# A change to a kernel

A Trainium2 kernel in raw Bass. Each change is traced through the code before it is run; then its result is given, and at the end why.

## The inputs

From the reference program:

~~~python
D_MODEL = 1024
BATCH = 1
SEQ = 1024
DEPTH = 2
N_A_LAYERS = DEPTH // 2
N_B_LAYERS = DEPTH - N_A_LAYERS
CHUNK = 128
SGU_WIDTH = D_MODEL
SGU_GROUPS = 8
SGU_GROUP_DIM = SGU_WIDTH // SGU_GROUPS
HEAD_DIM = 64
N_Q_HEADS = D_MODEL // HEAD_DIM
N_KV_HEADS = 4
Q_PER_KV = N_Q_HEADS // N_KV_HEADS
WINDOW = 128
BLOCK = WINDOW
D_FF = ((8 * D_MODEL // 3 + 255) // 256) * 256
CONV_WIDTH = 3
EPS = 1e-6
kernel_name = "yoco_gmlp_swa_sink_convffn"
_drawn_inputs = setup_inputs
def setup_inputs(seed: int = 0) -> dict:
    key = jax.random.key(seed)
    ks = jax.random.split(key, 20)
    def nrm(k, shape, scale):
        return jax.random.normal(k, shape, jnp.float32) * scale
    def gain(k, shape):
        return 1.0 + 0.1 * jax.random.normal(k, shape, jnp.float32)
    qd = N_Q_HEADS * HEAD_DIM
    return {
        "x": nrm(ks[0], (BATCH, SEQ, D_MODEL), 1.0),
        "a_norm": gain(ks[1], (N_A_LAYERS, D_MODEL)),
        "a_w_in": nrm(ks[2], (N_A_LAYERS, D_MODEL, 2 * SGU_WIDTH), D_MODEL ** -0.5),
        "a_v_norm": gain(ks[3], (N_A_LAYERS, SGU_WIDTH)),
        "a_w_s": nrm(ks[4], (N_A_LAYERS, SGU_GROUPS, CHUNK, CHUNK), CHUNK ** -0.5),
        "a_b_s": gain(ks[5], (N_A_LAYERS, SGU_GROUPS, CHUNK)),
        "a_w_out": nrm(ks[6], (N_A_LAYERS, SGU_WIDTH, D_MODEL), SGU_WIDTH ** -0.5),
        "f_norm": gain(ks[7], (DEPTH, D_MODEL)),
        "f_w_in": nrm(ks[8], (DEPTH, D_MODEL, 2 * D_FF), D_MODEL ** -0.5),
        "f_conv_w": nrm(ks[9], (DEPTH, CONV_WIDTH, 2 * D_FF), CONV_WIDTH ** -0.5),
        "f_conv_b": nrm(ks[10], (DEPTH, 2 * D_FF), 0.02),
        "f_w_out": nrm(ks[11], (DEPTH, D_FF, D_MODEL), D_FF ** -0.5),
        "kv_norm": gain(ks[12], (D_MODEL,)),
        "w_kv": nrm(ks[13], (D_MODEL, 2 * N_KV_HEADS * HEAD_DIM), D_MODEL ** -0.5),
        "k_norm": gain(ks[14], (HEAD_DIM,)),
        "b_norm": gain(ks[15], (N_B_LAYERS, D_MODEL)),
        "b_w_q": nrm(ks[16], (N_B_LAYERS, D_MODEL, qd), D_MODEL ** -0.5),
        "b_q_norm": gain(ks[17], (N_B_LAYERS, HEAD_DIM)),
        "b_sinks": nrm(ks[18], (N_B_LAYERS, N_Q_HEADS), 1.0),
        "b_w_o": nrm(ks[19], (N_B_LAYERS, qd, D_MODEL), qd ** -0.5),
    }
def setup_inputs(seed=0):
    import zlib
    import numpy as np
    out = dict(_drawn_inputs(seed))
    spreads = {}
    factors = {'f_conv_b': 3.245, 'k_norm': 3.597, 'b_norm': 3.514, 'b_q_norm': 3.514, 'b_sinks': 8.0}
    for name, (base, spread) in spreads.items():
        noise = np.random.default_rng([zlib.crc32(name.encode()), seed]).standard_normal(out[name].shape)
        drawn = base * np.exp(spread * noise) if base else spread * noise
        out[name] = __import__('jax').numpy.asarray(drawn.astype(out[name].dtype))
    for name, factor in factors.items():
        out[name] = (out[name] * factor).astype(out[name].dtype)
    return out
~~~

## The kernel

This version passes the check below. Parts that the changes do not touch are left out, as marked.

~~~python
from contextlib import ExitStack
import concourse.bass as bass
from concourse import mybir
P = 128
D = 1024
T = 1024
KT = D // P
NCH = T // P
HALF = T // 2
HD = 64
NKV = 4
QPK = 4
FF = 2816
FT = FF // P
PAIRS = FT // 2
HB = 1024
# ... lines 17 to 45 left out
SUB = 4 * P
# ... lines 47 to 52 left out
FW_IN = PLAIN_W + 7 * (QUADS - 2)
FW = FW_IN + STEPS
PROD_IN = PLAIN_P + 7 * (QUADS - 2)
PROD_F = PROD_IN + STEPS
COPIES = 8 + 2 * (QUADS - 2)
ADDS = 5 * (QUADS - 2)
# ... lines 59 to 67 left out
PLAIN_BANK = (((0, 1), (6, 7)), ((3, 4), (2, 1)))
PLAIN_AT = {(0, 0, 0): 1, (0, 1, 0): 2, (1, 0, 0): 3, (1, 1, 0): 4, (0, 0, 1): 5, (0, 1, 1): 6, (1, 0, 1): 7, (1, 1, 1): 8}
TOKENS_BESIDE = ((), (), (0,), (1,), (2,), (3,), (4, 5), (6, 7))
# ... lines 71 to 76 stand in the diff
OUT_TARGETS = (((0, 0, 1),), ((0, 0, 1),), ((1, 0, -1), (1, 4, 1)), ((1, 0, 1),), ((0, 4, 1),),
               ((0, 4, -1), (1, 4, -1)), ((1, 0, 1),))
OUT_ADDS = [(s, d, half, first + d, sign) for s in range(7) for d in range(4) for half, first, sign in OUT_TARGETS[s]]
# ... lines 80 to 84 left out
    return (T1, T3, T2, T4).index(t) * 4 + k + 1
def added(s, d):
    return max(i + 1 for i, a in enumerate(OUT_ADDS) if a[:2] == (s, d))
# ... lines 88 to 94 stand in the diff
    return m + 4 if m < TAIL - 1 else m + 3
def norm_at(norm):
    return norm // 2
# ... lines 98 to 100 left out
class Count:
    def __init__(self, start=0):
        self.start, self.n, self.i, self.stride, self.first = start, 0, None, 0, 0
    def add(self, k=1):
        self.n += k
        return self.now()
    def now(self, off=0):
        v = self.start + self.n + off
        return v if self.i is None else self.i * self.stride + v
    def some(self):
        return self.i is not None or self.start + self.n > 0
# ... lines 112 to 118 left out
def build(nc, x_t, w_av, w_au, w_ao, w_f_in, w_f_out, w_kv, w_q, w_o, w_s, b_s, params, c_dram, x_dram, out_t):
    ctx = ExitStack()
    with ctx:
        def sem(name):
            return ctx.enter_context(nc.semaphore(name))
        start = (nc.sbuf_base + 31) // 32 * 32
        plan = [0]
        ctx.enter_context(nc.sbuf_tensor("arena", [P, ARENA // 4], F32))
        def sb(name, shape, dt, at=None):
# ... lines 128 to 130 left out
            if at is not None:
# ... lines 132 to 136 left out
        xT = sb("xT", [P, 2, KT, HALF], F32)
# ... lines 138 to 141 left out
        nrm = sb("nrm", [P, 3, HB], F32)
        sqs = nrm[:, 1, :].rearrange("p (b t) -> p b t", b=2)
        acc = nrm[:, 2, :].rearrange("p (b t) -> p b t", b=2)
        w_at = plan[0]
        w_raw = sb("w_raw", [P, RING, HB], F32)
        raw_0 = sb("raw_0", [P, 4, SUB], F32, w_at)
        raw_1 = sb("raw_1", [P, 4, SUB], F32)
        fw_hi_2 = sb("fw_hi_2", [P, SUB], F32R)
        fw_lo_2 = sb("fw_lo_2", [P, SUB], F32R)
# ... lines 151 to 153 left out
        fw_hi_3 = sb("fw_hi_3", [P, 4, SUB], F32R, w_at)
        fw_lo_3 = sb("fw_lo_3", [P, 4, SUB], F32R)
# ... lines 156 to 164 left out
        blk_at = [at + 4 * 4 * HALF * n for n in range(14)]
        t_hi, t_lo, t_sum = {}, {}, {}
        for t, hi, lo in ((T1, 0, 12), (T4, 1, 13), (B22, 2, 5), (T2, 3, 6), (T3, 4, 7), (B11, 8, 10), (B21, 9, 11)):
            t_hi[t] = sb(f"t_hi_{t}", [P, 4, HALF], F32R, blk_at[hi])
            t_lo[t] = sb(f"t_lo_{t}", [P, 4, HALF], F32R, blk_at[lo])
            if t in (T1, T2, T3, T4):
                t_sum[t] = sb(f"t_sum_{t}", [P, 4, HALF], F32, blk_at[lo])
# ... lines 172 to 174 left out
        fw_hi_0 = sb("fw_hi_0", [P, 2, SUB], F32R, at + 14 * 4 * 4 * HALF)
        fw_lo_0 = sb("fw_lo_0", [P, 2, SUB], F32R)
        spare = plan[0]
        fw_hi_7 = sb("fw_hi_7", [P, SUB], F32R, spare)
        fw_lo_7 = sb("fw_lo_7", [P, SUB], F32R)
# ... lines 180 to 183 left out
        b11 = sb("b11", [P, PAIRS, HALF], F32, at)
        tail_hi_2 = sb("tail_hi_2", [P, SUB], F32R)
        b21 = sb("b21", [P, PAIRS, HALF], F32)
        b12 = sb("b12", [P, PAIRS, HALF], F32)
        a_sum = sb("a_sum", [P, PAIRS, SUB], F32)
        b22 = sb("b22", [P, PAIRS, HALF], F32)
        tail_hi = [sb(f"tail_hi_{n}", [P, SUB], F32R, at + (30 - 4 * n) * 1024) for n in range(2)] + [tail_hi_2]
        tail_lo = [sb(f"tail_lo_{n}", [P, SUB], F32R, at + (62 - 4 * n) * 1024) for n in range(3)]
# ... lines 192 to 194 left out
        raw = [raw_1, raw_0]
# ... lines 196 to 216 left out
        banks = ctx.enter_context(nc.psum_tensor("banks", [P, 8, HALF], F32))
        def flat(b0, n):
            return banks[:, b0:b0 + n, :].rearrange("p b t -> p (b t)")
        def z_part(q, r, h):
            return xT[:, 0, 4 * q + 2 * r + h, :]
# ... lines 222 to 225 left out
        def w_sum(n):
            return nrm[:, n // 2, n % 2 * SUB:(n % 2 + 1) * SUB]
        def weight(q, source):
            return raw[q][:, RAW[source], :] if source in RAW else w_sum(SUMS.index(source))
# ... lines 230 to 239 stand in the diff
        def t_f32(t, k):
            return t_sum[t][:, k, :]
        def twice(ap):
# ... lines 243 to 315 left out
        dve_step = sem("dve_step")
# ... lines 317 to 320 left out
        fw_ready = sem("fw_ready")
        prod_full = sem("prod_full")
        z_copied = sem("z_copied")
        z_added = sem("z_added")
        tap_first = sem("tap_first")
        taps_done = sem("taps_done")
# ... lines 327 to 333 stand in the diff
        token_summed = sem("token_summed")
        c_hi_done = sem("c_hi_done")
        c_ready = sem("c_ready")
# ... lines 337 to 344 left out
        block = ctx.enter_context(nc.Block())
        @block.sync
        def _(sp):
            use = [Count() for _ in range(RING)]
            def load(slot, src):
                n = use[slot]
                if n.some():
                    sp.wait_ge(w_ready[slot], n.now())
                sp.dma_start(w_raw[:, slot, :], src).then_inc(w_landed[slot], 16)
                n.add()
            sp.dma_start(par[:, :], params).then_inc(par_landed, 16)
            def x_load(half, *ks):
                tok = slice(half * HALF, (half + 1) * HALF)
                for k in ks:
                    sp.dma_start(xT[:, half, k, :], x_t[k * P:(k + 1) * P, tok]).then_inc(x_landed[half][k // 2], 16)
# ... lines 360 to 365 left out
            sp.dma_start(ug[:, 0, :], w_s).then_inc(ws_landed, 16)
            sp.dma_start(bs_bc[:, :, :].rearrange("p g t -> p (g t)"),
                         b_s.rearrange("(a n) -> a n", a=1).broadcast_to([P, HB])).then_inc(bs_landed, 16)
            def looped(first, trips, body, strides):
                with sp.Fori(first, first + trips) as i:
                    for c, st in zip(use, strides):
                        c.enter(i, st, first)
                    body(i)
                    for c in use:
                        c.leave(trips)
            def pairs(w, n):
                def body(i):
                    load(0, w[i * 2])
                    load(1, w[i * 2 + 1])
                looped(n[0], n[1], body, (1, 1))
# ... lines 381 to 383 left out
            def x_save(layer, half):
                for b in range(2):
                    sp.wait_ge(out_free[b], (BANKS_B if layer else BANKS_A) - (0 if half else KT // 2))
                sp.dma_start(x_dram[half].rearrange("p k t -> p (k t)"),
                             xT[:, half, :, :].rearrange("p k t -> p (k t)")).then_inc(x_saved[half], 16)
            def quad(q, src, splits=None):
                if splits is not None:
                    sp.wait_ge(fw_ready, splits)
                sp.dma_start(raw[q][:, :, :].rearrange("p b c -> p (b c)"), src).then_inc(raw_landed[q], 16)
# ... lines 393 to 396 left out
            def ffn(layer):
                w0, d0 = FW * layer - 6, FT * layer
                w2, p2 = FW * layer + FW_IN, PROD_F * layer + PROD_IN
                def store(i, r):
                    done = i * 2 + (d0 + 2 - r)
                    to = c_dram[bass.ds(i * 2 + (d0 + r), 1), :, :].rearrange("a p t -> (a p) t")
                    sp.wait_ge(c_done, done)
                    sp.dma_start(to, y_row(1, r)).then_inc(c_stored[r], 16)
# ... lines 405 to 416 stand in the diff
                    tile = d0 + kh * PAIRS
                    sp.dma_start(to[:, k0:k1, :], c_dram[tile + k0:tile + k1, :, half * HALF:(half + 1) * HALF]
                                 .rearrange("k p t -> p k t")).then_inc(b_landed[name][g], 16)
                def back(half, dh):
                    sp.dma_start(xT[:, half, 4 * dh:4 * dh + 4, :], x_dram[half][:, 4 * dh:4 * dh + 4, :]
                                 ).then_inc(x_back[half][dh], 16)
                def result(half, dt):
                    sp.wait_ge(f_added, f0 + final(half, dt))
                    sp.dma_start(out_t[dt * P:(dt + 1) * P, half * HALF:(half + 1) * HALF],
                                 xT[:, half, dt, :]).then_inc(out_stored, 16)
                base = layer * QUADS
                for s in range(RING):
                    sp.wait_ge(w_ready[s], use[s].now())
# ... lines 430 to 435 left out
                with sp.Fori(1, PAIRS - 1) as i:
                    quad(0, w_f_in[i * 2 + (base + 2)], i * 14 + (w0 + STEADY.index((0, "P3")) + 1))
                    store(i - 1, 1)
                    store(i - 1, 0)
# ... lines 440 to 446 stand in the diff
                sp.wait_ge(prod_full, p2 - 5)
                for r in range(2):
                    sp.wait_ge(c_stored[r], 16 * (PAIRS * layer + 8))
                tokens("b21", 0)
                sp.wait_ge(prod_full, p2 - 3)
# ... lines 452 to 505 stand in the diff
                            result(half, dt)
                    for dt in range(4):
                        result(1, dt)
            ffn(0)
            sp.wait_ge(fw_ready, FW)
# ... lines 511 to 516 left out
            sp.wait_ge(out_stored, 16 * 2 * KT)
        @block.gpsimd
        def _(pool):
# ... lines 520 to 537 left out
            def weight_sums(layer, i, q):
# ... lines 539 to 541 left out
                pool.wait_ge(fw_ready, i * 14 + (w0 + 7 * q - 2))
# ... lines 543 to 546 left out
                pool.wait_ge(fw_ready, i * 14 + (w0 + 7 * q))
# ... lines 548 to 557 left out
            def out_sums(layer):
                p2, w2 = PROD_F * layer + PROD_IN, FW * layer + FW_IN
                sums, s3s = 64 * layer, 32 * layer
                def block(g, b):
                    k0, k1 = TOKEN_GROUPS[g]
                    return w_f_out[layer * PAIRS + k0:layer * PAIRS + k1, :, b * SUB:(b + 1) * SUB].rearrange("k p c -> p k c")
                def tiles(to, g):
                    k0, k1 = TOKEN_GROUPS[g]
                    return to[:, k0:k1, :]
                pool.wait_ge(prod_full, p2 - 4)
# ... lines 568 to 573 stand in the diff
                    pool.wait_ge(fw_ready, w2 + 2 * PAIRS + TOKEN_GROUPS[g][1])
                    pool.wait_ge(a_summed[g], sums + 32)
                    nc.gpsimd.dma_start(tiles(a_sum, g), block(g, A11), accum_op=ALU.add).then_inc(a_summed[g], 16)
                def s3_second(g):
                    pool.wait_ge(s3_summed[g], s3s + 16)
                    nc.gpsimd.dma_start(tiles(b21, g), block(g, A21), accum_op=ALU.add).then_inc(s3_summed[g], 16)
                for g in range(3):
                    pool.wait_ge(token_summed, 4 * PAIRS * layer + 2 * PAIRS + TOKEN_GROUPS[g][1])
                    nc.gpsimd.dma_start(tiles(b21, g), block(g, A11)).then_inc(s3_summed[g], 16)
                    pool.wait_ge(fw_ready, w2 + 3 * PAIRS + TOKEN_GROUPS[g][1])
                    pool.wait_ge(a_summed[g], sums + 48)
                    nc.gpsimd.dma_start(tiles(a_sum, g), block(g, A12), accum_op=ALU.add).then_inc(a_summed[g], 16)
# ... lines 586 to 620 left out
            def v_lower(j, part):
                t = slice(4 * part, 4 * part + 4)
# ... lines 623 to 657 left out
        @block.scalar
        def _(act):
# ... lines 660 to 676 left out
            def loop(first, trips, counts, body):
                with act.Fori(first, first + trips) as i:
                    for c, st in counts:
                        c.enter(i, st, first)
                    body(i)
                    for c, st in counts:
                        c.leave(trips)
            def x_upper(half, k):
                act.wait_ge(x_landed[half][k // 2], 32)
                nc.scalar.activation(h_hi_a[:, k, half * HALF:(half + 1) * HALF], xT[:, half, k, :], ACT.Copy,
# ... lines 687 to 712 left out
            def rows_keep(half):
                act.wait_ge(r_full, half + 1)
                nc.scalar.activation(acc[:, half, :], banks[:, R_BANK[0][half], :], ACT.Copy).then_inc(rows_kept, 1)
            def v_gelu(s, cb):
                for n in range(NCH):
                    last = nc.scalar.activation(v_sb[:, n, cb * 256:(cb + 1) * 256],
                                                banks[:, 4 * s + n // 2, n % 2 * 256:(n % 2 + 1) * 256],
# ... lines 720 to 738 left out
            def vn_upper(n):
                act.wait_ge(vf_done, n)
                nc.scalar.activation(vn_hi[:, :, :], nrm[:, 0, :].rearrange("p (n c) -> p n c", c=P),
# ... lines 742 to 747 left out
            def mixed(g):
                act.wait_ge(mix_full, g_n.add())
                act.wait_ge(y_done, g_n.now())
                nc.scalar.activation(nrm[:, 1, :].rearrange("p (n t) -> p n t", t=P),
# ... lines 752 to 767 left out
            def y_upper(half, g):
                tok, n = slice(half * HALF, (half + 1) * HALF), slice(4 * half, 4 * half + 4)
# ... lines 770 to 818 left out
            def kv_upper(half, k):
                act.wait_ge(f_added, final(half, k))
                if half == 0 and k == 0:
                    act.wait_ge(c_ready, 5 * PAIRS)
                    act.wait_ge(fw_ready, FW_IN + TAIL)
                if half and k >= 5:
                    act.wait_ge(prod_full, PROD_F)
                nc.scalar.activation(h_hi_b[:, k, half * HALF:(half + 1) * HALF], xT[:, half, k, :],
                                     ACT.Copy).then_inc(h_hi_done, 1)
            def ffn(layer, norm):
                w0, p0, e0, m0 = FW * layer - 6, PROD_F * layer + 2, ADDS * layer - 10, COPIES * layer + 4
# ... lines 830 to 832 left out
                def upper(i, n, second=False):
                    q, p = STEADY[n % 14]
                    source = PRODUCTS[p][0]
                    if second and n < RING_F:
                        act.wait_ge(prod_full, PROD_F * layer + PRIOR[n])
                    else:
                        act.wait_ge(prod_full, i * 14 + (p0 + n - RING_F + 1))
# ... lines 840 to 844 left out
                def plain_copy(q, r, half):
                    act.wait_ge(prod_full, PROD_F * layer + 8 * half + (2 + 2 * q if half else 4 * q) + r + 3)
                    nc.scalar.activation(z_part(q, r, half), banks[:, PLAIN_BANK[q][half][r], :],
                                         ACT.Copy).then_inc(z_copied, 1)
                def copy(i, q, r, product):
                    act.wait_ge(prod_full, product)
                    act.wait_ge(taps_done, i * 4 + (k0 + 2 * q - 2 - r))
                    nc.scalar.activation(z_part(q, r, 0), banks[:, 3 * q, :], ACT.Copy).then_inc(z_copied, 1)
# ... lines 853 to 870 left out
                def body(i, more=True, second=False):
                    for q in range(2):
                        n = 7 * q
                        end = i * 14 + (p0 + n)
                        upper(i, n + 5, second)
                        tap(i - 1 + q, 1 - q, 0, q == 0 and second)
                        copy(i, q, 1, end + 1)
                        upper(i, n + 6, second)
                        if q == 0:
                            upper(i, 7)
                        elif more:
                            upper(i, 14)
                        if q:
                            silu(i, 1)
                        if second and q == 0:
                            silu(0, 1)
                            silu(0, 0)
                        copy(i, q, 0, end + 3)
                        for m in range(3):
                            if q == 0:
                                upper(i, 8 + m)
                            elif more:
                                upper(i, 15 + m)
                            elif m < 2:
                                out_upper(m)
                            else:
                                gated_upper(0)
                                gated_upper(1)
                            if q and m == 0:
                                silu(i, 0)
                        if q == 0:
                            upper(i, 11)
                        elif more:
                            upper(i, 18)
                        else:
                            out_upper(2)
                        tap(i, q, 1)
                w2 = FW * layer + FW_IN
                def out_upper(n):
# ... lines 910 to 912 left out
                    elif n == TAIL:
                        act.wait_ge(fw_ready, w2 + 5 * PAIRS + 3 + 1)
                    elif n >= TAIL + 3:
# ... lines 916 to 922 stand in the diff
                        act.wait_ge(a_summed[min(k // 4, 2)], 64 * layer + OUT_SUMMED[s])
                    nc.scalar.activation(out_slot(n)[0], out_weight(n), ACT.Copy).then_inc(fw_hi_done, 1)
                def gated_upper(n):
# ... lines 926 to 930 left out
                    if s in (0, 1, 6):
                        name = {0: "b21", 1: "b11", 6: "b22"}[s]
# ... lines 933 to 936 left out
                def out_phase():
# ... lines 938 to 941 left out
                    for m in range(1, STEPS):
# ... lines 943 to 945 left out
                        if n is not None and n < STEPS:
# ... lines 947 to 984 left out
                body(1, True, True)
                with act.Fori(2, PAIRS - 1) as i:
                    body(i)
                body(PAIRS - 1, False)
# ... lines 989 to 997 left out
            def head_squares(s):
                if heads.some():
                    act.wait_ge(hms_done, heads.now())
                nc.scalar.activation(nrm[:, 0:2, :].rearrange("p a n -> p (a n)"), flat(4 * s, 4),
# ... lines 1002 to 1039 left out
            def p_upper(m, off=0):
                st = slice(1 if m == 0 else 0, 2)
                act.wait_ge(pT_full, blk.now(off - 1))
                nc.scalar.activation(pT_hi[:, m % 2, st, :], banks[:, 2 + st.start:4, :],
                                     ACT.Copy).then_inc(pT_hi_done, 1)
            def o_upper(m, off=0):
                act.wait_ge(o_full, blk.now(off - 2))
                o_ps = banks[:, 7, :].rearrange("p (m e t) -> p m e t", m=2, e=2)
# ... lines 1048 to 1051 left out
            def v_upper(j, part):
                t = slice(4 * part, 4 * part + 4)
# ... lines 1054 to 1064 left out
            def core(j):
                for n in range(NCH):
                    block, more = NCH * j + n, j + 1 < NKV
                    if block >= 2:
                        p_upper((n - 2) % NCH)
                    if block >= 3:
                        o_upper((n - 3) % NCH)
                    if n + 1 < NCH or more:
# ... lines 1073 to 1079 left out
                    if n + 2 < NCH or more:
                        q_upper((block + 2) // NCH, (block + 2) % NCH)
# ... lines 1082 to 1093 left out
                    if more:
# ... lines 1095 to 1140 left out
        def _(dve):
# ... lines 1142 to 1190 left out
            def add_out(b, dt, half):
                dve.wait_ge(out_full[b], outs[b].add())
                x = xT[:, half, bass.ds(dt, 1), :].rearrange("p a t -> p (a t)")
                nc.vector.tensor_tensor(x, banks[:, 4 + b, :], x, ALU.add).then_inc(out_free[b], 1)
# ... lines 1195 to 1198 left out
            def x_lower(half, k):
                tok = slice(half * HALF, (half + 1) * HALF)
# ... lines 1201 to 1230 left out
            v_sq = nrm[:, 0:2, :].rearrange("p a (n c) -> p (a n) c", c=256)
# ... lines 1232 to 1248 left out
            vf = nrm[:, 0, :].rearrange("p (n c) -> p n c", c=P)
# ... lines 1250 to 1257 left out
            def mixed(g, s, between=nothing):
                dve.wait_ge(mix_gain, g_n.add())
                m = nrm[:, 1, :].rearrange("p (n t) -> p n t", t=P)
# ... lines 1261 to 1295 left out
            def y_lower(half, g):
                tok, n = slice(half * HALF, (half + 1) * HALF), slice(4 * half, 4 * half + 4)
# ... lines 1298 to 1313 left out
            def block_lower(layer, b):
                dve.wait_ge(fw_hi_done, FW * layer + b + 1)
                nc.vector.tensor_tensor(plain_lo[b], raw[b // 4][:, (0, 2, 1, 3)[b % 4], :], plain_hi[b].bitcast(F32),
                                        ALU.subtract).then_inc(fw_ready, 1)
            def scaled(layer, norm, half, k):
# ... lines 1319 to 1321 left out
                nc.vector.scalar_tensor_tensor(out=t_f32(((B11, B21), (B12, B22))[half][k // 4], k % 4),
                                               in0=xT[:, half, k, :], scalar=par[:, gain + k:gain + k + 1],
                                               in1=banks[:, R_BANK[norm][half], :],
# ... lines 1325 to 1357 left out
            def ffn(layer, norm, beside, ending):
                w0, p0, e0, m0 = FW * layer - 6, PROD_F * layer + 2, ADDS * layer - 10, COPIES * layer + 4
                d0, k0 = FT * layer, 2 * QUADS * layer
                w2, p2 = FW * layer + FW_IN, PROD_F * layer + PROD_IN
                conv = COL_CONV + layer * 8 * FT
                def lower(i, n):
                    q, p = STEADY[n % 14]
# ... lines 1365 to 1374 stand in the diff
                    nc.vector.tensor_tensor(z_part(q, 1, 1), banks[:, 3 * q + 1, :], z_part(q, 1, 0),
                                            ALU.subtract).then_inc(z_added, 1)
                def c22(i, q, end):
                    dve.wait_ge(prod_full, end)
                    dve.wait_ge(z_added, i * 10 + (e0 + 5 * q + 2))
                    nc.vector.tensor_tensor(z_part(q, 1, 1), z_part(q, 1, 1), banks[:, 3 * q + 2, :],
                                            ALU.subtract).then_inc(z_added, 1)
                def c21(i, q, end):
# ... lines 1383 to 1391 stand in the diff
                    y, z = y_row(q, r), z_row(q, r)
                    link(nc.vector.scalar_tensor_tensor(
                        out=y[:, 1:T], in0=z[:, 0:T - 1],
                        scalar=par[:, bass.ds(i * 2 + (q * FT + r + conv + 2 * FT), 1)],
                        in1=y[:, 1:T], op0=ALU.mult, op1=ALU.add))
                def tap_2(i, q, r):
                    y, z = y_row(q, r), z_row(q, r)
                    nc.vector.scalar_tensor_tensor(
                        out=y[:, 2:T], in0=z[:, 0:T - 2],
                        scalar=par[:, bass.ds(i * 2 + (q * FT + r + conv), 1)],
                        in1=y[:, 2:T], op0=ALU.mult, op1=ALU.add).then_inc(taps_done, 1)
                def product(i, r):
# ... lines 1404 to 1411 stand in the diff
                        def split(s):
                            if q == 0 or s < 2:
                                lower(i, n + s + 5)
                            elif more:
                                lower(i, n + s + 5)
                            elif s == 3:
                                out_lower(0)
                            elif s == 4:
                                gated_lower(0)
                                out_lower(1)
                            elif s == 5:
                                gated_lower(1)
# ... lines 1424 to 1431 stand in the diff
                        tap_2(j, o, 1)
                        u2(i, q, end + 2)
                        split(2)
                        tap_1(j, o, 0)
                        split(3)
                        tap_2(j, o, 0)
                        u3(i, q, end + 4)
                        split(4)
                        if q == 0:
                            product(i - 1, 1)
                        c22(i, q, end + 5)
                        split(5)
                        if q == 0:
                            product(i - 1, 0)
                        c21(i, q, end + 6)
                        split(6)
                c0, f0 = STEPS * layer, 36 * layer
                def out_lower(n):
# ... lines 1450 to 1452 left out
                    dve.wait_ge(fw_hi_done, w2 + n + 1)
                    nc.vector.tensor_tensor(lo, out_weight(n), hi.bitcast(F32), ALU.subtract).then_inc(fw_ready, 1)
# ... lines 1455 to 1458 left out
                def token_sum(n):
                    s, k = n // PAIRS, n % PAIRS
                    g = min(k // 4, 2)
                    if s == 1:
                        dve.wait_ge(b_landed["b12"][g], 16 * (layer + 1))
                        nc.vector.tensor_tensor(b11[:, k, :], b12[:, k, :], b11[:, k, :],
                                                ALU.subtract).then_inc(token_summed, 1)
                    elif s == 2:
                        dve.wait_ge(b_landed["b22"][g], 16 * (layer + 1))
                        nc.vector.tensor_tensor(b11[:, k, :], b11[:, k, :], b22[:, k, :],
                                                ALU.subtract).then_inc(token_summed, 1)
                    elif s == 3:
                        nc.vector.tensor_tensor(b11[:, k, :], b11[:, k, :], b21[:, k, :],
                                                ALU.add).then_inc(token_summed, 1)
                    elif s == 4:
                        nc.vector.tensor_tensor(b12[:, k, :], b22[:, k, :], b12[:, k, :],
                                                ALU.subtract).then_inc(token_summed, 1)
                def out_add(s, d):
                    if d < 3:
                        dve.wait_ge(f_full, 21 * layer + 3 * s + d + 1)
                    else:
                        dve.wait_ge(prod_full, p2 + (s + 1) * PAIRS)
                    bank = (BANKS_U, BANKS_V)[s % 2][d]
                    for i, (s1, d1, half, dt, sign) in enumerate(OUT_ADDS):
                        if (s1, d1) == (s, d):
                            prior = [j + 1 for j in range(i) if OUT_ADDS[j][2:4] == (half, dt)]
                            if prior:
                                dve.wait_ge(f_added, f0 + prior[-1])
                            else:
                                dve.wait_ge(x_back[half][dt // 4], 16 * (layer + 1))
                            nc.vector.tensor_tensor(xT[:, half, dt, :], xT[:, half, dt, :], banks[:, bank, :],
                                                    ALU.add if sign > 0 else ALU.subtract).then_inc(f_added, 1)
                def out_phase():
                    i = PAIRS - 1
                    c12(i, 1, p2)
                    out_lower(3)
                    tap_1(i, 1, 1)
                    tap_2(i, 1, 1)
                    product(i, 1)
                    gated_lower(3)
                    out_lower(4)
                    tap_1(i, 1, 0)
                    gated_lower(4)
                    tap_2(i, 1, 0)
                    out_lower(5)
                    product(i, 0)
# ... lines 1505 to 1513 stand in the diff
                        if m >= TAIL:
                            beside(m - TAIL)
                    for d in range(4):
                        out_add(6, d)
# ... lines 1518 to 1537 left out
                lower(1, 0)
                lower(1, 1)
                for t in (T2, T3):
                    for k in range(4):
# ... lines 1542 to 1551 stand in the diff
                ending()
            def kv_lower(half, k):
                tok = slice(half * HALF, (half + 1) * HALF)
                if half == 0 and k == 0:
                    dve.wait_ge(fw_ready, FW_IN + TAIL)
# ... lines 1557 to 1573 left out
            def head_norm(s, dst):
                n = heads.add()
                dve.wait_ge(hsq_done, n)
                link(nc.vector.tensor_reduce(small[:, 1, :],
                                             nrm[:, 0:2, :].rearrange("p a (h d) -> p (a h) d", d=HD),
# ... lines 1579 to 1616 left out
            def p_lower(m, off=0):
                st = slice(1 if m == 0 else 0, 2)
                dve.wait_ge(pT_hi_done, blk.now(off - 1))
                nc.vector.tensor_tensor(pT_lo[:, m % 2, st, :], banks[:, 2 + st.start:4, :],
                                        pT_hi[:, m % 2, st, :].bitcast(F32), ALU.subtract).then_inc(pT_ready, 1)
            def o_lower(m, off=0):
                dve.wait_ge(o_hi_done, blk.now(off - 2))
                o_ps = banks[:, 7, :].rearrange("p (m e t) -> p m e t", m=2, e=2)
                for e in range(2):
                    part = slice(e * HD, (e + 1) * HD)
                    last = nc.vector.tensor_tensor(o_lo[part, :, m * P:(m + 1) * P], o_ps[part, :, e, :],
                                                   o_hi[part, :, m * P:(m + 1) * P].bitcast(F32), ALU.subtract)
# ... lines 1629 to 1638 left out
            def core(j):
                sinks = par[:, COL_SINK + j * QPK:COL_SINK + (j + 1) * QPK]
                dve.wait_ge(bias_done, grp.now())
                for n in range(NCH):
                    block, more = NCH * j + n, j + 1 < NKV
                    b0 = 1 if n == 0 else 0
                    dve.wait_ge(lg_full, blk.now(1))
                    if block >= 2:
                        dve.wait_ge(pT_full, blk.now(-1))
                    nc.vector.memset(small[:, 4, 28:29], 0.0)
                    for h in range(QPK):
                        last = nc.vector.tensor_tensor_reduce(
                            lg[:, n % 2, h, b0:2, :].rearrange("p b s -> p (b s)"),
                            banks[:, h // 2, h % 2 * 256:h % 2 * 256 + P * (2 - b0)],
# ... lines 1653 to 1658 left out
                    if block >= 2:
                        p_lower((n - 2) % NCH)
                    if block >= 3:
# ... lines 1662 to 1670 left out
                    if more and n == 7:
# ... lines 1672 to 1713 left out
        @block.tensor
        def _(pe):
            use = [Count() for _ in range(RING)]
            def loop(first, trips, counts, body):
                with pe.Fori(first, first + trips) as i:
                    for c, st in counts:
                        c.enter(i, st, first)
                    body(i)
                    for c, st in counts:
                        c.leave(trips)
            def mean(norm, half, added):
                pe.wait_ge(sq_added, added)
                for t in range(4):
                    mm = nc.tensor.matmul(banks[:, R_BANK[norm][half], t:t + 1], acc[:, half, t * P:(t + 1) * P],
# ... lines 1728 to 1822 left out
            def mix(g):
# ... lines 1824 to 1827 left out
                for n in range(NCH):
                    to = banks[:, 4 + n // 2, n % 2 * 256:(n % 2 + 1) * 256]
# ... lines 1830 to 1884 left out
            def ffn(layer, norm):
                w0, p0, e0, m0 = FW * layer - 6, PROD_F * layer + 2, ADDS * layer - 10, COPIES * layer + 4
                r0, f0 = 32 * layer, 16 * layer
                w2, p2 = FW * layer + FW_IN, PROD_F * layer + PROD_IN
                def plain(q, half, kh):
                    t = ((B11, B21), (B12, B22))[half][kh]
                    for r in range(2):
                        pe.wait_ge(fw_ready, FW * layer + 4 * q + 2 * kh + r + 1)
# ... lines 1893 to 1912 left out
                def part(n, q, p, k):
# ... lines 1914 to 1918 left out
                def operands(i, n):
                    pe.wait_ge(fw_ready, i * 14 + (w0 + n + 1))
# ... lines 1921 to 1938 left out
                def body(i):
                    for n in range(14):
                        q, p = STEADY[n]
                        operands(i, n)
                        if p == "P1":
                            pe.wait_ge(z_copied, i * 4 + (m0 + 2 * q - 2))
                        elif p == "P6":
                            pe.wait_ge(z_added, i * 10 + (e0 + 5 * q - 6))
                        elif p == "P2":
                            pe.wait_ge(z_copied, i * 4 + (m0 + 2 * q + 1))
                        elif p == "P7":
                            pe.wait_ge(z_added, i * 10 + (e0 + 5 * q + 1))
                        elif p == "P5":
                            pe.wait_ge(z_added, i * 10 + (e0 + 5 * q - 5))
                        elif p == "P4":
                            pe.wait_ge(z_added, i * 10 + (e0 + 5 * q + 2))
                        elif p == "P3":
                            pe.wait_ge(z_added, i * 10 + (e0 + 5 * q + 3))
                        for k in range(4):
                            mm = part(n, q, p, k)
                        mm.then_inc(prod_full, 1)
# ... lines 1960 to 1962 left out
                def out_step(n):
                    s, k = n // PAIRS, n % PAIRS
                    hi, lo = out_slot(n)
                    pe.wait_ge(fw_ready, w2 + n + 1)
# ... lines 1967 to 2005 left out
            def logits(n, off):
# ... lines 2007 to 2010 left out
                for h in range(QPK):
                    to = banks[:, h // 2, h % 2 * 256:(h % 2 + 1) * 256]
# ... lines 2013 to 2054 left out
            def core(j):
                for n in range(NCH):
                    block, more = NCH * j + n, j + 1 < NKV
# ... lines 2058 to 2104 left out
def kernel(**inputs):
# ... lines 2106 to 2151 left out
    result = run_bass_kernel_spmd(nc, [feeds], core_ids=[0])
    return np.ascontiguousarray(result.results[0]["out_t"].T).reshape(1, T, D)
~~~

## The check

Each version is built for the chip and then run in the instruction-level simulator with its race detector on. The run must end, and the outputs must be finite and agree with the reference within bounds. A version can fail by a data race, a semaphore race, a deadlock, NaN or inf, wrong values, a read of memory that it has not written, or a refusal by the build. The simulator fills memory that was never written with NaN and refuses most reads of bytes that still belong to an earlier tile. The race detector takes semaphore waits and drains, with what follows from them, as order. Queue order serves between TensorE's matmuls and transposes, except in the row-tile case below; on another engine it does not order a compute instruction's write after an earlier compute instruction's read, whatever the distance. It also counts as data races, when nothing orders them, two engines on one PSUM bank and 32-partition quadrant, reads included; two matmuls from different row tiles of one tiling mode into one bank and quadrant; and two Pool instructions in which different Q7 cores both read or both write the same 16 partitions, the cores being counted from each operand's start partition. A wait on an engine's compute instruction covers its earlier compute instructions. Most reads of SBUF or PSUM bytes last written under another tensor's name are refused, padding included.

## Change 1, to the kernel above

~~~diff
--- before.py
+++ after.py
@@ -71,6 +71,7 @@
 TAIL = 6 * PAIRS
 BANKS_U, BANKS_V = (0, 1, 6, 7), (2, 3, 4, 5)
 A12, A11, A21, A22 = range(4)
+DIRECT = 10
 OUT_STEPS = ("P2", "P1", "P5", "P6", "P4", "P7", "P3")
 OUT_DIRECT = {0: (0, A12), 1: (PAIRS, A11), 4: (2 * PAIRS, A22)}
 OUT_SUMMED = {2: 32, 3: 48, 6: 64}
@@ -88,7 +89,7 @@
 def final(half, dt):
     return max(i + 1 for i, a in enumerate(OUT_ADDS) if a[2:4] == (half, dt))
 def ring_uses(r, m):
-    return len([i for i in range(m) if i % 4 == r])
+    return len([i for i in range(m) if i % DIRECT == r])
 def split_at(m):
     if m == TAIL - 1:
         return None
@@ -230,10 +231,15 @@
         def out_slot(n):
             return (fw_hi[2 + n % 5], fw_lo[2 + n % 5]) if n < TAIL else (tail_hi[(n - TAIL) % 4],
                                                                           tail_lo[(n - TAIL) % 4])
+        def direct_slot(m):
+            r = m % DIRECT
+            if r < 4:
+                return raw_1[:, r, :]
+            return nrm[:, 2, (r - 4) * SUB:(r - 3) * SUB] if r < 6 else raw_0[:, r - 6, :]
         def out_weight(n):
             s, k = n // PAIRS, n % PAIRS
             if s in OUT_DIRECT:
-                return raw_1[:, (OUT_DIRECT[s][0] + k) % 4, :]
+                return direct_slot(OUT_DIRECT[s][0] + k)
             return b21[:, k, :] if s == 5 else a_sum[:, k, :]
         def out_token(n):
             return (b21, b11, b11, b11, b11, b12, b22)[n // PAIRS][:, n % PAIRS, :]
@@ -327,7 +333,7 @@
         silu_done = sem("silu_done")
         c_done = sem("c_done")
         c_stored = [sem(f"c_stored{r}") for r in range(2)]
-        d_landed = [sem(f"d_landed{s}") for s in range(4)]
+        d_landed = [sem(f"d_landed{s}") for s in range(DIRECT)]
         b_landed = {b: [sem(f"{b}_landed{g}") for g in range(3)] for b in ("b11", "b12", "b21", "b22")}
         a_summed = [sem(f"a_summed{g}") for g in range(3)]
         s3_summed = [sem(f"s3_summed{g}") for g in range(3)]
@@ -405,12 +411,11 @@
                 c0, f0 = STEPS * layer, 36 * layer
                 def direct(m):
                     first, block = OUT_DIRECT[(0, 1, 4)[m // PAIRS]]
-                    n = (0, 1, 4)[m // PAIRS] * PAIRS + m % PAIRS
-                    if m >= 4:
-                        prior = m - 4
+                    if m >= DIRECT:
+                        prior = m - DIRECT
                         sp.wait_ge(fw_ready, w2 + (0, 1, 4)[prior // PAIRS] * PAIRS + prior % PAIRS + 1)
-                    sp.dma_start(raw_1[:, m % 4, :], w_f_out[layer * PAIRS + m % PAIRS][:, block * SUB:(block + 1) * SUB]
-                                 ).then_inc(d_landed[m % 4], 16)
+                    sp.dma_start(direct_slot(m), w_f_out[layer * PAIRS + m % PAIRS][:, block * SUB:(block + 1) * SUB]
+                                 ).then_inc(d_landed[m % DIRECT], 16)
                 def tokens(name, g):
                     to, kh, half = {"b11": (b11, 0, 0), "b12": (b12, 0, 1), "b21": (b21, 1, 0), "b22": (b22, 1, 1)}[name]
                     k0, k1 = TOKEN_GROUPS[g]
@@ -440,7 +445,7 @@
                     quad(1, w_f_in[i * 2 + (base + 3)], i * 14 + (w0 + STEADY.index((1, "P3")) + 1))
                 i = PAIRS - 1
                 sp.wait_ge(fw_ready, i * 14 + (w0 + STEADY.index((0, "P3")) + 1))
-                for m in range(4):
+                for m in range(6):
                     direct(m)
                 store(i - 1, 1)
                 store(i - 1, 0)
@@ -452,54 +457,52 @@
                 for r in range(2):
                     sp.wait_ge(c_stored[r], 16 * (PAIRS * layer + 10))
                 tokens("b21", 1)
-                for m in (4, 5, 6):
+                sp.wait_ge(fw_ready, w2)
+                for m in range(6, DIRECT):
                     direct(m)
                 sp.wait_ge(prod_full, p2)
                 tokens("b11", 0)
-                direct(7)
-                direct(8)
+                direct(10)
                 store(i, 1)
-                direct(9)
-                direct(10)
+                direct(11)
                 store(i, 0)
-                direct(11)
+                direct(12)
+                direct(13)
                 for r in range(2):
                     sp.wait_ge(c_stored[r], 16 * PAIRS * (layer + 1))
                 tokens("b21", 2)
-                direct(12)
                 tokens("b11", 1)
-                direct(13)
+                direct(14)
                 tokens("b11", 2)
-                direct(14)
+                direct(15)
+                direct(16)
                 back(0, 0)
-                direct(15)
+                direct(17)
                 tokens("b12", 0)
-                direct(16)
-                tokens("b12", 1)
-                direct(17)
-                tokens("b12", 2)
                 direct(18)
                 direct(19)
-                tokens("b22", 0)
+                tokens("b12", 1)
                 direct(20)
                 direct(21)
+                tokens("b12", 2)
+                tokens("b22", 0)
+                direct(22)
                 tokens("b22", 1)
-                direct(22)
+                direct(23)
+                tokens("b22", 2)
                 back(1, 0)
-                direct(23)
                 back(1, 1)
-                direct(24)
-                tokens("b22", 2)
-                direct(25)
+                for m in range(24, 32):
+                    direct(m)
                 back(0, 1)
+                if layer:
+                    for dt in range(4):
+                        result(0, dt)
+                direct(32)
                 if layer == 0:
+                    sp.wait_ge(fw_ready, w2 + 4 * PAIRS + 8)
                     for n in range(2):
                         load(n, w_kv[n])
-                else:
-                    for dt in range(4):
-                        result(0, dt)
-                for m in range(26, 3 * PAIRS):
-                    direct(m)
                 if layer:
                     for half in range(2):
                         for dt in range(4, KT):
@@ -568,6 +571,7 @@
                 for g in range(3):
                     nc.gpsimd.dma_start(tiles(a_sum, g), block(g, A21)).then_inc(a_summed[g], 16)
                 for g in range(3):
+                    pool.wait_ge(fw_ready, w2 + 12 + 3 * g)
                     pool.wait_ge(a_summed[g], sums + 16)
                     nc.gpsimd.dma_start(tiles(a_sum, g), block(g, A22), accum_op=ALU.add).then_inc(a_summed[g], 16)
                 for g in range(3):
@@ -916,7 +920,8 @@
                         act.wait_ge(prod_full, p2 + n - 3)
                     if s in OUT_DIRECT:
                         m = OUT_DIRECT[s][0] + k
-                        act.wait_ge(d_landed[m % 4], 16 * (ring_uses(m % 4, 3 * PAIRS) * layer + m // 4 + 1))
+                        r = m % DIRECT
+                        act.wait_ge(d_landed[r], 16 * (ring_uses(r, 3 * PAIRS) * layer + m // DIRECT + 1))
                     elif s == 5:
                         act.wait_ge(s3_summed[min(k // 4, 2)], 32 * (layer + 1))
                     else:
@@ -1365,10 +1370,11 @@
                     dve.wait_ge(fw_hi_done, i * 14 + (w0 + n + 1))
                     nc.vector.tensor_tensor(fw_lo[n % RING_F], weight(q, PRODUCTS[p][0]),
                                             fw_hi[n % RING_F].bitcast(F32), ALU.subtract).then_inc(fw_ready, 1)
-                def u2(i, q, end):
+                aside = nrm[:, 2, 0:HALF]
+                def u2(i, q, end, to=None):
                     dve.wait_ge(prod_full, end)
                     dve.wait_ge(z_copied, i * 4 + (m0 + 2 * q + 1))
-                    nc.vector.tensor_tensor(z_part(q, 0, 1), banks[:, 3 * q + 1, :], z_part(q, 1, 0),
+                    nc.vector.tensor_tensor(z_part(q, 0, 1) if to is None else to, banks[:, 3 * q + 1, :], z_part(q, 1, 0),
                                             ALU.subtract).then_inc(z_added, 1)
                 def u3(i, q, end):
                     dve.wait_ge(prod_full, end)
@@ -1383,9 +1389,10 @@
                     dve.wait_ge(prod_full, end)
                     nc.vector.tensor_tensor(z_part(q, 1, 0), banks[:, 3 * q + 1, :], z_part(q, 1, 0),
                                             ALU.subtract).then_inc(z_added, 1)
-                def c12(i, q, end):
+                def c12(i, q, end, part=None):
                     dve.wait_ge(prod_full, end)
-                    nc.vector.tensor_tensor(z_part(q, 0, 1), banks[:, 3 * q + 2, :], z_part(q, 0, 1),
+                    nc.vector.tensor_tensor(z_part(q, 0, 1), banks[:, 3 * q + 2, :],
+                                            z_part(q, 0, 1) if part is None else part,
                                             ALU.subtract).then_inc(z_added, 1)
                 def tap_1(i, q, r):
                     dve.wait_ge(tap_first, i * 4 + (k0 + 2 * q + 2 - r))
@@ -1404,8 +1411,31 @@
                     dve.wait_ge(silu_done, i * 2 + (d0 + 2 - r))
                     dve.wait_ge(taps_done, i * 4 + (k0 + 4 - r))
                     nc.vector.tensor_tensor(y_row(1, r), y_row(1, r), y_row(0, r), ALU.mult).then_inc(c_done, 1)
-                def body(i, more=True, second=False):
-                    for q in range(2):
+                def second_quads():
+                    end = p0 + 14
+                    tap_1(0, 0, 1)
+                    tap_2(0, 0, 1)
+                    lower(1, 5)
+                    u2(1, 0, end + 2, aside)
+                    tap_1(0, 0, 0)
+                    tap_2(0, 0, 0)
+                    u3(1, 0, end + 4)
+                    lower(1, 6)
+                    c22(1, 0, end + 5)
+                    tap_1(0, 1, 1)
+                    lower(1, 7)
+                    tap_2(0, 1, 1)
+                    c21(1, 0, end + 6)
+                    lower(1, 8)
+                    tap_1(0, 1, 0)
+                    lower(1, 9)
+                    tap_2(0, 1, 0)
+                    lower(1, 10)
+                    product(0, 1)
+                    lower(1, 11)
+                    product(0, 0)
+                def body(i, more=True, quads=(0, 1)):
+                    for q in quads:
                         n = 7 * q
                         end = i * 14 + (p0 + n)
                         j, o = i - 1 + q, 1 - q
@@ -1424,8 +1454,7 @@
                                 out_lower(2)
                             elif s == 6:
                                 gated_lower(2)
-                        if q or not second:
-                            c12(j, o, end)
+                        c12(j, o, end, aside if len(quads) == 1 else None)
                         split(0)
                         tap_1(j, o, 1)
                         split(1)
@@ -1505,9 +1534,11 @@
                     for m in range(2, STEPS):
                         if 2 < m < STEPS - 2:
                             gated_lower(m + 2)
-                            token_sum(m + 2)
-                        if m >= PAIRS and 1 <= m % PAIRS <= 4:
-                            out_add(m // PAIRS - 1, m % PAIRS - 1)
+                        if m >= 4:
+                            token_sum(m - 4)
+                        late = 5 if m < 2 * PAIRS else 0
+                        if m >= PAIRS and 1 <= m % PAIRS - late <= 4:
+                            out_add(m // PAIRS - 1, m % PAIRS - late - 1)
                         n = split_at(m)
                         if n is not None and n < STEPS:
                             out_lower(n)
@@ -1542,10 +1573,8 @@
                         token_lower(layer, t, k)
                 for n in (2, 3, 4):
                     lower(1, n)
-                for r in (1, 0):
-                    tap_1(0, 0, r)
-                    tap_2(0, 0, r)
-                body(1, True, True)
+                second_quads()
+                body(1, True, (1,))
                 loop(2, PAIRS - 3, [(steps, 4)], body)
                 body(PAIRS - 1, False)
                 out_phase()
~~~

### Trace

1. The diff, in order.
 - `DIRECT = 10` is added, and `ring_uses` counts modulo 10.
 - `direct_slot`: r 0-3 in `raw_1`, r 4-5 in `nrm[:, 2]`, r 6-9 in `raw_0`. `out_weight` reads through it.
 - `d_landed` grows from 4 to 10 semaphores.
 - SP `direct` waits for m-10. The tail order of directs, tokens, backs, results and `w_kv` loads changes, with new `fw_ready` waits.
 - Pool waits `fw_ready, w2 + 12 + 3 * g` before adding A22.
 - ACT's `d_landed` target changes.
 - DVE: `u2` and `c12` gain an `aside` buffer, and `second_quads` replaces quad 0 of `body(1)`.
 - DVE `out_phase`: `token_sum(m - 4)` replaces `m + 2`, and `out_add` of step 0 moves to m = 17..20.

2. Ring counts. m runs 0..32. r = 0,1,2 are used 4 times and the others 3, as `ring_uses(r, 33)` gives. For m = 32 in layer 1, r = 2, the target is 16*(4+3+1) = 128, eight DMAs of 16. For m = 9 in layer 1 it is 16*(3+0+1) = 64. Can two DMAs share a semaphore in flight? `direct(m)` waits for the split of m-10, and the upper copy of that split waited for the landing. The counts hold.

3. Slot reuse. `direct(10)` waits w2+1 (n=0), `direct(21)` waits n=11, and `direct(32)` has prior 22, n=44, target w2+45. `fw_ready` is raised by `out_lower` after `fw_hi_done`, so both readers of the slot are done. `split_at` keeps n ascending.

4. First uses. Directs 0-3 keep the old wait on quad 0's P3 split for `raw_1`. Directs 6-9 write `raw_0` after `fw_ready, w2`. With QUADS = 22 the last input split is i=10, n=13: 140-6+14 = 148, which is FW_IN if PLAIN_W is 8, matching eight `block_lower` calls. So `raw_0` has no reader left. Directs 4-5 write `nrm[:, 2]`. The weight sums name `nrm[:, n // 2]`; four sums fill planes 0 and 1, consistent with `acc` on plane 2.

5. Does `w_kv` overwrite a live direct? Loads 0 and 1 fill 8 KiB, exactly `raw_0`. Its last direct is m=29, n=44+7=51, freed at w2+52, and the new wait is w2+4*11+8 = w2+52. In layer 1 no such load is made. This closes exactly at its bound.

6. Does the SP order deadlock? `direct(10)` to `direct(13)` need n up to 3; `out_lower(3)` runs before either last `product`, and the stores need those products. `direct(14)` to `direct(17)` need n=4..7, issued by m=3. `tokens("b12", 0)` follows and is first needed by `token_sum(11)` at m=15. `back(0, 0)` precedes `out_add(0, 0)` at m=17. `back(1, 1)` follows `direct(23)`, which needs n=13, before its use at m=34. `back(0, 1)` follows `direct(31)`, which needs n=21, against a use at m=56. The results of half 0, dt<4, need adds of step 1, at m=23..26, and directs to m=31 (n=53) are already issued. `direct(32)` is n=54, so nothing needed earlier is held back.

7. Do earlier b12 and b22 loads overwrite live bytes? Both follow `prod_full, p2`, after which the token operands at those blocks have no matmul reader. The `tail_lo` tensors inside b12 are written near m=62 and later.

8. Pool. Group 2 waits w2+18, reached by `out_lower(17)` at m=13. Step 2's first `a_sum` split, n=22, is at m=18. No cycle.

9. `token_sum(m - 4)`. For n=11 it runs at m=15, while `gated_lower(11)` ran at m=9. Its result feeds n=22, whose lower is at m=20. In general the sum for n comes five iterations before `gated_lower(n + 11)`. The last sum, n=54, is at m=58, and its reader n=65 is lowered at m=63. Pool's `b21` rewrite waits for `2 * PAIRS + TOKEN_GROUPS[g][1]` sums, now complete at m=47 for the last group, against n=55 split at m=51.

10. `out_add(0, d)` at m=17..20 still precedes `out_add(1, d)` at 23..26, so the `f_added` order stands. Step 2 reuses BANKS_U only from n=22.

11. `second_quads` at i=1, q=0, with `end` = p0+14. The lowers are 5,6,...,11, seven in order. The adds are u2, u3, c22, c21, then c12 in `body(1, True, (1,))`: `z_added` 1..5, as before. Taps are (0,0,1), (0,0,0), (0,1,1), (0,1,0), the order `taps_done` had.

12. Is plain z overwritten under a tap? `u2` would write the second half of row (0,0), which `tap_1(0, 0, 0)` still reads, and `aside` avoids that. `u3` writes row (0,1): `tap_2(0, 0, 1)` raised `taps_done` to 1, ACT's copy waited for it, and `u2` waited for that copy. `c12` writes `z_part(0,0,1)` after `tap_2(0, 0, 0)`: `u3`'s increment to 2 covers that tap, PE's P4 waits for 2, and `c12` waits for the later product. The same chain orders the write and read of `aside`. PE's `mean` read `acc` before the products that `u2` waits for.

13. Is there a cycle in quad 0? `u2` needs ACT's copy r=1, which needs tap 1 only. ACT's two silus come before copy r=0; rows of q=0 need taps 1 and 2. `u3` needs P7, which needs `z_added` 1. `c22` needs P5. `c21` needs P4 with `z_added` 2 and split 5. `lower(1, 8)` needs ACT past copy r=0, whose inputs (end+3, tap 2) exist by then. It finishes.

14. Does ACT overwrite `y_row(0, r)` before the late products read it? `product(0, 1)` and `product(0, 0)` now follow `c21`; formerly they preceded it, so a `z_added` wait inside ACT's `tap(1, 0, 1)` would have covered them. ACT's tap body is left out, and so is any `c_done` wait in it. The printed lines show no fault, only the loss of that possible cover.

15. Operands: `aside` is fp32 SBUF with 512 columns, matching the bank. DVE takes one PSUM input in each changed op. Six semaphores are added; the total cannot be formed.

16. Weighing: no printed line leads to a failure. The riskiest new access is the `w_kv` load over `raw_0`, closed by the w2+52 wait, with the late products of step 14 as the residual doubt. The forecast is a pass.

Verdict before the run: it passes the check (chance of passing: 70 in 100).

### Result

The version passed the check.

## Why change 1 passed

A near version failed with a data race:

~~~text
RaceCondition: Single-core race (core 0)
READ(xT_49) without proper synchronization with prior op WRITE(xT_49) which is DVE instruction #279, but this READ is only synchronized with DVE instructions through #277.
Prior Instruction I-4638 : DVE TensorTensor wait:S[z_copied]>=9 out=[dt.float32@xT_49_set+512:[[8192, 128], [1, 512]]] in=[dt.float32@banks_set+512:[[4096, 128], [1, 512]], dt.float32@xT_49_set+1024:[[8192, 128], [1, 512]]] op=AluOpType.subtract  update:S[z_added]++1
[cut]
~~~

From that version to this one:

~~~diff
--- before.py
+++ after.py
@@ -1371,8 +1371,9 @@
                     nc.vector.tensor_tensor(fw_lo[n % RING_F], weight(q, PRODUCTS[p][0]),
                                             fw_hi[n % RING_F].bitcast(F32), ALU.subtract).then_inc(fw_ready, 1)
-                def u2(i, q, end):
+                aside = nrm[:, 2, 0:HALF]
+                def u2(i, q, end, to=None):
                     dve.wait_ge(prod_full, end)
                     dve.wait_ge(z_copied, i * 4 + (m0 + 2 * q + 1))
-                    nc.vector.tensor_tensor(z_part(q, 0, 1), banks[:, 3 * q + 1, :], z_part(q, 1, 0),
+                    nc.vector.tensor_tensor(z_part(q, 0, 1) if to is None else to, banks[:, 3 * q + 1, :], z_part(q, 1, 0),
                                             ALU.subtract).then_inc(z_added, 1)
                 def u3(i, q, end):
@@ -1389,7 +1390,8 @@
                     nc.vector.tensor_tensor(z_part(q, 1, 0), banks[:, 3 * q + 1, :], z_part(q, 1, 0),
                                             ALU.subtract).then_inc(z_added, 1)
-                def c12(i, q, end):
+                def c12(i, q, end, part=None):
                     dve.wait_ge(prod_full, end)
-                    nc.vector.tensor_tensor(z_part(q, 0, 1), banks[:, 3 * q + 2, :], z_part(q, 0, 1),
+                    nc.vector.tensor_tensor(z_part(q, 0, 1), banks[:, 3 * q + 2, :],
+                                            z_part(q, 0, 1) if part is None else part,
                                             ALU.subtract).then_inc(z_added, 1)
                 def tap_1(i, q, r):
@@ -1415,5 +1417,5 @@
                     tap_2(0, 0, 1)
                     lower(1, 5)
-                    u2(1, 0, end + 2)
+                    u2(1, 0, end + 2, aside)
                     tap_1(0, 0, 0)
                     tap_2(0, 0, 0)
@@ -1453,5 +1455,5 @@
                             elif s == 6:
                                 gated_lower(2)
-                        c12(j, o, end)
+                        c12(j, o, end, aside if len(quads) == 1 else None)
                         split(0)
                         tap_1(j, o, 1)
~~~

The easiest place to break is quad 0 of the first steady pair. The passing kernel ran `for r in (1, 0):` with `tap_1(0, 0, r)` and `tap_2(0, 0, r)` before `body(1, True, True)`. `second_quads` puts `u2` ahead of `tap_1(0, 0, 0)`. Its former output, `z_part(0, 0, 1)`, is the second half of the row that this tap and `tap_2(0, 0, 0)` still read.

`u2(1, 0, end + 2, aside)` redirects that write to `nrm[:, 2, 0:HALF]`. `c12` takes `aside` as its input and writes `z_part(0, 0, 1)` only after the taps. One increment and two waits order this. `u3` raises `z_added` to 2 behind `tap_2(0, 0, 0)`, P4 waits for 2, and `c12` waits for the products.

The near version's message names a write at `xT_49_set+512`, from bank 1 and `xT+1024`, with `S[z_copied]>=9`. That is `u2` with i=1, q=0 in layer 0: 1*4+4+1 = 9. The reader is cut from the message and is likely `tap_1(0, 0, 0)`, the next printed reader of that row, covered only through DVE #277 against #279. By the code, that tap would also take pair 1's partial result in place of the second half of pair 0's row; those values were not run. The deciding rule comes from the code: a row stays intact until its last tap.

On a chip. No chip run of this version is shown, and a pass in the simulator leaves that open.

The trace in hindsight. The forecast was right. Step 12 decided it: it asked whether `u2` overwrites row (0,0) under its taps, and closed that with `aside` and the P4 chain. Step 5 closes exactly: m=29 gives n=51, freed at w2+52, and the new wait is w2+44+8. Step 9's last `b21` sum is n=43 at m=47, before split 55 at m=51.

Step 14 rests on left-out lines of ACT's tap; the pass settles that doubt for the checker only. Step 4 infers `PLAIN_W` and QUADS, and step 7 asserts that the token blocks have no matmul reader left, without quoting one. Step 16 ranks the `w_kv` load as riskiest, while the near version broke at `u2`.

To carry over. When delayed taps are moved in among the next block's steps, list every write that now precedes a tap and check that it misses the row still to be read. If it is sent to a side buffer, check that its later consumer reads that buffer and writes back after the last tap.
